# A change to a kernel

A Trainium2 kernel in raw Bass. Each change is traced through the code before it is run; then its result is given, and at the end why.

## The inputs

From the reference program:

~~~python
D_MODEL = 1024
BATCH = 1
SEQ = 512
DEPTH = 2
CHUNK = 64
N_EVEN = (DEPTH + 1) // 2
N_ODD = DEPTH // 2
GLA_HEADS = 4
GLA_DK = 64
GLA_DV = 128
GLA_GATE_RANK = 16
GLA_TAU = 16.0
SWA_Q_HEADS = 8
SWA_KV_HEADS = 2
SWA_HEAD_DIM = 64
SWA_WINDOW = 128
SWA_WINDOW_CHUNKS = SWA_WINDOW // CHUNK
ROPE_THETA = 10000.0
GDN_HEADS = 8
GDN_DK = 128
GDN_DV = 128
CONV_K = 4
CONV_CH = 2 * GDN_HEADS * GDN_DK + GDN_HEADS * GDN_DV
D_FF = ((8 * D_MODEL + 3 * 256 - 1) // (3 * 256)) * 256
ALPHA = (2 * DEPTH) ** 0.25
BETA_INIT = (8 * DEPTH) ** -0.25
LN_EPS = 1e-5
RMS_EPS = 1e-6
EVEN_WIDTHS = (GLA_HEADS * GLA_DK, GLA_HEADS * GLA_DK, GLA_HEADS * GLA_DV, GLA_GATE_RANK,
               GLA_HEADS * GLA_DV, SWA_Q_HEADS * SWA_HEAD_DIM, SWA_KV_HEADS * SWA_HEAD_DIM,
               SWA_KV_HEADS * SWA_HEAD_DIM)
EVEN_IN = sum(EVEN_WIDTHS)
EVEN_MIX = GLA_HEADS * GLA_DV + SWA_Q_HEADS * SWA_HEAD_DIM
ODD_WIDTHS = (CONV_CH, GDN_HEADS, GDN_HEADS, GDN_HEADS * GDN_DV)
def setup_inputs(seed: int = 0) -> dict:
    key = jax.random.key(seed)
    ks = jax.random.split(key, 24)
    f32 = jnp.float32
    nrm = lambda kk, shape, scale: jax.random.normal(kk, shape, f32) * scale
    dt0 = jnp.exp(jax.random.uniform(ks[10], (N_ODD, GDN_HEADS), f32, math.log(1e-3), math.log(1e-1)))
    return {
        'x': nrm(ks[0], (BATCH, SEQ, D_MODEL), 1.0),
        'ev_w_in': nrm(ks[1], (N_EVEN, D_MODEL, EVEN_IN), D_MODEL ** -0.5),
        'ev_gla_w_a2': nrm(ks[2], (N_EVEN, GLA_GATE_RANK, GLA_HEADS * GLA_DK), GLA_GATE_RANK ** -0.5),
        'ev_gla_b_a': nrm(ks[3], (N_EVEN, GLA_HEADS * GLA_DK), 0.1),
        'ev_gla_norm_g': 1.0 + nrm(ks[4], (N_EVEN, GLA_HEADS * GLA_DV), 0.02),
        'ev_swa_sinks': nrm(ks[5], (N_EVEN, SWA_Q_HEADS), 1.0),
        'ev_w_out': nrm(ks[6], (N_EVEN, EVEN_MIX, D_MODEL), BETA_INIT * EVEN_MIX ** -0.5),
        'od_w_in': nrm(ks[7], (N_ODD, D_MODEL, ODD_IN), D_MODEL ** -0.5),
        'od_conv_w': nrm(ks[8], (N_ODD, CONV_K, CONV_CH), CONV_K ** -0.5),
        'od_a_log': jnp.log(jax.random.uniform(ks[9], (N_ODD, GDN_HEADS), f32, 1.0, 16.0)),
        'od_dt_bias': dt0 + jnp.log(-jnp.expm1(-dt0)),
        'od_norm_g': 1.0 + nrm(ks[11], (N_ODD, GDN_DV), 0.02),
        'od_w_out': nrm(ks[12], (N_ODD, ODD_MIX, D_MODEL), BETA_INIT * ODD_MIX ** -0.5),
        'ffn_w_gate': nrm(ks[13], (DEPTH, D_MODEL, D_FF), D_MODEL ** -0.5),
        'ffn_w_up': nrm(ks[14], (DEPTH, D_MODEL, D_FF), D_MODEL ** -0.5),
        'ffn_w_down': nrm(ks[15], (DEPTH, D_FF, D_MODEL), BETA_INIT * D_FF ** -0.5),
        'ln1_g': 1.0 + nrm(ks[16], (DEPTH, D_MODEL), 0.02),
        'ln1_b': nrm(ks[17], (DEPTH, D_MODEL), 0.02),
        'ln2_g': 1.0 + nrm(ks[18], (DEPTH, D_MODEL), 0.02),
        'ln2_b': nrm(ks[19], (DEPTH, D_MODEL), 0.02),
    }
def setup_inputs(seed=0):
    import zlib
    import numpy as np
    out = dict(_drawn_inputs(seed))
    spreads = {}
    factors = {'ev_gla_w_a2': 3.332,
     'ev_gla_b_a': 8.0,
     'ev_gla_norm_g': 8.0,
     'ev_swa_sinks': 8.0,
     'od_norm_g': 67.017}
    for name, (base, spread) in spreads.items():
        noise = np.random.default_rng([zlib.crc32(name.encode()), seed]).standard_normal(out[name].shape)
        drawn = base * np.exp(spread * noise) if base else spread * noise
        out[name] = jnp.asarray(drawn.astype(out[name].dtype))
    for name, factor in factors.items():
        out[name] = (out[name] * factor).astype(out[name].dtype)
    return out
~~~

## The kernel

This version passes the check below. Parts that the changes do not touch are left out, as marked.

~~~python
from contextlib import ExitStack
import numpy as np
import concourse.bass as bass
from concourse import mybir
F32 = mybir.dt.float32
F32R = mybir.dt.float32r
I32 = mybir.dt.int32
ALU = mybir.AluOpType
ACT = mybir.ActivationFunctionType
AX = mybir.AxisListType.X
P = 128
D = 1024
SEQ = 512
NT = SEQ // P
KD = D // P
CH = 64
NC = SEQ // CH
# ... lines 18 to 22 left out
GH, GDK, GDV, GRANK, TAU = 4, 64, 128, 16, 16.0
# ... lines 24 to 30 left out
GK0 = GQ0 + GH * GDK
GV0 = GK0 + GH * GDK
GA0 = GV0 + GH * GDV
GR0 = GA0 + GRANK
SQ0 = GR0 + GH * GDV
SKV0 = SQ0 + QH * HD
OQ0, OK0, OV0 = 0, D, 2 * D
BA0 = CONV_CH
OG0 = BA0 + 2 * GDN_H
WCOLS = 2048
LEVELS = (32, 64)
# ... lines 42 to 49 stand in the diff
    eye32 = (i[:, None] % SB == j[None, :]).astype(np.float32)
    neg32 = np.where(j[None, :] < i[:, None] % SB, 0.0, NEG).astype(np.float32)
    own32 = (i[:, None] // SB == np.arange(P // SB)[None, :]).astype(np.float32)
    spans = []
    for lv in LEVELS:
        last = i // (2 * lv) * (2 * lv) + lv - 1
        lo, hi = np.minimum(i, last), np.maximum(i, last)
        spans.append(((i[:, None] > lo[None, :]) & (i[:, None] <= hi[None, :])).astype(np.float32))
    small = np.concatenate([own32, ones32, eye32, neg32] + spans, 1)
    inv = np.float32(10000.0) ** (-np.arange(RH, dtype=np.float32) / np.float32(RH))
    ang = np.arange(SEQ, dtype=np.float32)[:, None] * inv[None, :]
    rope = np.stack([np.cos(ang), np.sin(ang)], 1).astype(np.float32)
    rope = rope.reshape(NT, P, 2 * RH).transpose(1, 0, 2).reshape(P, -1)
    keep = np.broadcast_to((np.arange(SEQ) % CH != 0).astype(np.float32), (P, SEQ))
    return {
        "c_eye": np.eye(P, dtype=np.float32),
        "c_upto": upto,
        "c_odd": np.ascontiguousarray(np.concatenate([(neg_t == 0.0).astype(np.float32), neg_t], 1)),
        "c_rope": np.ascontiguousarray(rope),
        "c_keep": np.ascontiguousarray(keep),
        "c_small": np.ascontiguousarray(small),
    }
def weight_plan(A):
# ... lines 73 to 94 left out
    add_tm(("gv",), ev, KD, GV0, 512)
    add_tm(("gr",), ev, KD, GR0, 512)
    for half in range(2):
        add_tm(("mix", 0, half), A["ev_w_out"][0], KD, half * 512, 512)
    ffn(0)
    for part, c0 in ((1, OK0), (0, OQ0), (2, OV0)):
        for n in range(0, KD, 2):
            add(("conv", part * KD + n), od, 0, KD, c0 + n * P, 256)
    for half in range(2):
        add_tm(("og", half), od, KD, OG0 + half * 512, 512)
    for half in range(2):
        add_tm(("mix", 1, half), A["od_w_out"][0], KD, half * 512, 512)
# ... lines 107 to 109 left out
ROWS32_AT = 8
GRAM_FROM, QGRAM_FROM = 2, 11
BLOCKS_AT, ROWS_FROM = 12, 13
CONV_ORDER = [part * KD + n for part in (1, 0, 2) for n in range(KD)]
# ... lines 114 to 121 stand in the diff
    tiles = range(NT)
    def ln(i):
        u.extend(("xT", i, k) for k in range(KD))
    def ffn(layer):
# ... lines 126 to 128 left out
            u.extend(("down", layer, half, t) for t in tiles)
    u += [("sq", t) for t in tiles] + [("skv", t) for t in tiles] + [("const", 0), ("const", 1)]
    u += [("gq", 0), ("gq", 1), ("gk", 0), ("gk", 1), ("ga",)]
    for t in tiles:
# ... lines 133 to 143 stand in the diff
    ln(2)
    for i, n in enumerate(CONV_ORDER):
        u.append(("conv", n))
        if i == 1:
            u.append(("ba_fm",))
# ... lines 149 to 158 left out
    for t in tiles:
        def filler(place):
            return [FILLERS[t, place]] if (t, place) in FILLERS else []
        def both(*names):
            return [(name, t, hg) for name in names for hg in range(2)]
# ... lines 164 to 172 stand in the diff
        u += both("o", "u") if t else both("u", "o")
        u += both("kv") if t < NT - 1 else []
    u += TAIL_FILLERS[1] + [("oT", 1, NT - 1, 0), ("oT", 1, NT - 1, 1)]
    u += [("mix", 1, half, t) for half in range(2) for t in tiles if ("mix", 1, half, t) not in FILLED]
    ln(3)
    ffn(1)
# ... lines 179 to 185 stand in the diff
        elif key == FILLERS[0, -1]:
            ring, turn = [0, 1, 2, 3, 6, 7, 4, 5], 0
        if key in held:
            b = held[key]
# ... lines 190 to 195 left out
def trunk_kernel(nc, A, out):
# ... lines 197 to 203 left out
    with ctx:
        base = (nc.sbuf_base + 63) // 64 * 64
        here = [base]
        def sb(name, shape, dt=F32, at=None):
            size = (int(np.prod(shape[1:])) * 4 + 31) // 32 * 32
            off = here[0] if at is None else at
            if at is None:
                here[0] += size
            assert off + size <= nc.sbuf_usable_end, (name, off + size)
            return nc.alloc_sbuf_tensor_at(name, shape, dt, offset=off)
# ... lines 214 to 254 left out
        g_mu = sb("g_mu", [P, GH])
        g_var = sb("g_var", [P, GH])
        ARENA = here[0]
        q_pad = sb("q_pad", [P, GH, SEQ])
        g_q = sb("g_q", [P, 2, SEQ])
        g_k = sb("g_k", [P, 2, SEQ])
# ... lines 261 to 263 left out
        g_v = sb("g_v", [P, NT, GH * GDV])
        g_r_at = here[0]
        g_r = sb("g_r", [P, NT, GH * GDV])
        warm = sb("warm", [P, SEQ], F32R, at=g_r_at)
        g_ga = sb("g_ga", [P, SEQ])
        g_a2 = sb("g_a2", [P, GH * GDK])
# ... lines 270 to 278 stand in the diff
        s_v = sb("s_v", [P, NT, KVH * HD])
        s_vsh = sb("s_vsh", [P, NT, KVH * HD])
        s_qT = sb("s_qT", [P, QH // 2, SEQ])
        s_kT = sb("s_kT", [P, 2 * KVH, CH + SEQ])
# ... lines 283 to 297 left out
        qkv = sb("qkv", [P, 3 * KD, SEQ])
# ... lines 299 to 308 left out
        ba_fm = sb("ba_fm", [P, SEQ], at=here[0])
# ... lines 310 to 347 left out
        def bank(key):
            return banks[slot[key][0]]
        def full(e, key):
            if e is nc.vector or e is nc.scalar:
                e.drain()
            e.wait_ge(bank_full[slot[key][0]], slot[key][1] + 1)
        def taken(e, key):
            e.wait_ge(bank_taken[slot[key][0]], slot[key][1] + 1)
        def take(ins, key):
            ins.then_inc(bank_taken[slot[key][0]], 1)
# ... lines 358 to 370 left out
        def low_part_there(e, i, k):
            e.wait_ge(s[("x_lo_even", "x_lo_odd")[k % 2]], KD // 2 * i + k // 2 + 1)
# ... lines 373 to 412 left out
        tile_cols = [slice(t * P, (t + 1) * P) for t in range(NT)]
# ... lines 414 to 516 left out
        def _(pool):
# ... lines 518 to 522 left out
            def low_parts(i):
                for k in range(1, KD, 2):
                    pool.wait_ge(s["x_hi_ready"], KD * i + k + 1)
# ... lines 526 to 529 left out
            pool.memset(s_kT[:, :, 0:CH], 0.0).then_inc(zeroed, 1)
            pool.memset(q_pad[:, :, :], 0.0).then_inc(zeroed, 1)
            pool.memset(g_at[:, :, :], 0.0).then_inc(zeroed, 1)
# ... lines 533 to 619 left out
        def _(act):
            steps = [0]
            split = [0]
            def link(ins):
                steps[0] += 1
                ins.then_inc(s["act_step"], 1)
                act.wait_ge(s["act_step"], steps[0])
# ... lines 627 to 636 left out
            def round_x(i):
                for k in range(KD):
                    taken(act, ("xT", i, k))
                    act.activation(x_hi[:, k, :], f_ab[:, k % 4, :], ACT.Copy).then_inc(s["x_hi_ready"], 1)
# ... lines 641 to 648 left out
                    act.activation(x_hi[:, 4 * i:4 * i + 4, tile_cols[t]], fm4(("oT", layer, t, i)),
                                   ACT.Copy).then_inc(s["o_hi_ready"], 1)
# ... lines 651 to 672 left out
            def round_first(k):
                act.wait_ge(x_fm_landed[k], 16)
                act.activation(x_hi[:, k, :], x_fm[:, k, :], ACT.Copy).then_inc(s["x_hi_ready"], 1)
# ... lines 676 to 691 left out
            act.dma_start(s_vsh[CH:P, :, :], s_v[0:CH, :, :]).then_inc(s["sv_shifted"], 16)
            act.dma_start(s_vsh[0:CH, 1:NT, :], s_v[CH:P, 0:NT - 1, :]).then_inc(s["sv_shifted"], 16)
# ... lines 694 to 702 left out
            take(act.activation(g_ga[:, :], bank(("ga",))[:, :], ACT.Copy), ("ga",))
            split_to(first_block[("gv",)] + 1)
            for t in range(NT):
                full(act, ("qT", t))
                take(act.activation(s_qT[:, :, tile_cols[t]], fm4(("qT", t)), ACT.Copy), ("qT", t))
                full(act, ("kT", t))
                take(act.activation(s_kT[:, :, CH + t * P:CH + (t + 1) * P], fm4(("kT", t)), ACT.Copy), ("kT", t))
# ... lines 710 to 718 left out
            split_to(first_block[("gr",)])
            for t in range(NT):
                full(act, ("gv", t))
                take(act.activation(g_v[:, t, :], bank(("gv", t))[:, :], ACT.Copy), ("gv", t))
            split_to(first_block[("gr",)] + 1)
            for t in range(NT):
                full(act, ("kd", t))
                take(act.activation(g_kdt[:, :, :], bank(("kd", t))[:, 0:2 * P].rearrange("p (k n) -> p k n", k=2),
                                    ACT.Copy), ("kd", t))
                for g in range(KVH):
# ... lines 729 to 742 stand in the diff
                   .then_inc(s["o_rstd"], 1)
                if t:
                    round_o(0, t - 1)
            round_o(0, NT - 1)
            split_to(first_block[("mix", 0, 1)])
            full(act, ("mix", 0, 0, NT - 1))
# ... lines 749 to 753 left out
            split_to(first_block[("conv", KD)])
            layer_norm(2)
            split_to(first_block[("conv", KD)] + 1)
# ... lines 757 to 761 left out
            def silu_conv(i):
                n = CONV_ORDER[i]
                taken(act, ("conv", n))
                act.activation(qkv[:, n, :], conv_acc(i), ACT.Silu).then_inc(s["conv_silu"], 1)
            for i, n in enumerate(CONV_ORDER):
                split_to(first_block[("conv", n - n % 2)] + 1)
                full(act, ("conv", n))
                act.activation(conv_acc(i), bank(("conv", n))[:, :], ACT.Copy,
# ... lines 770 to 794 left out
                if i == BLOCKS_AT:
                    act.wait_ge(s["a32_out"], 16)
                    act.wait_ge(s["x_affine"], 4 * NT)
                    for q in range(P // SB):
                        rows = slice(q * SB, (q + 1) * SB)
# ... lines 800 to 815 left out
            def filler(t, place):
                name = FILLERS.get((t, place))
                if name is not None and name[0] == "og":
                    full(act, name)
                    take(act.activation(gate_s[:, name[2], name[1] * 512:(name[1] + 1) * 512], bank(name)[:, :],
                                        ACT.Silu), name)
# ... lines 822 to 876 left out
        def _(dve):
            steps = [0]
            def link(ins):
                steps[0] += 1
                ins.then_inc(s["dve_step"], 1)
                dve.wait_ge(s["dve_step"], steps[0])
            def k4(key):
                return bank(key)[:, :].rearrange("p (k n) -> p k n", k=4)
            def across(col, n):
                return col.unsqueeze(2).broadcast_to([col.shape[0], col.shape[1], n])
            def over_heads(mat, heads):
                return mat.unsqueeze(1).broadcast_to([mat.shape[0], heads, mat.shape[1]])
            def round_x(i):
                gcol = 32 * ((i + 1) % 2) + 8 * ((i - 1) // 2)
                def low(k):
                    dve.wait_ge(s["x_hi_ready"], KD * i + k + 1)
# ... lines 893 to 903 left out
            def round_o(layer, t):
                for i in range(2):
                    dve.wait_ge(s["o_hi_ready"], 2 * (NT * layer + t) + i + 1)
                    cols = x_hi[:, 4 * i:4 * i + 4, tile_cols[t]].bitcast(F32)
                    take(dve.tensor_tensor(x_lo[:, 4 * i:4 * i + 4, tile_cols[t]], k4(("oT", layer, t, i)), cols,
                                           ALU.subtract), ("oT", layer, t, i))
# ... lines 910 to 941 left out
            def add_sublayer(i, group, layer, half, t):
                key = (group, layer, half, t)
                if i > 1:
                    dve.wait_ge(s["x_affine"], 2 * NT * (i - 2) + 2 * (t + 1))
                else:
                    dve.wait_ge(s["x_landed"], 16)
                full(dve, key)
                cols = x_tm[:, t, half * 512:(half + 1) * 512]
                take(dve.scalar_tensor_tensor(cols, cols, ALPHA, bank(key)[:, :], ALU.mult, ALU.add), key)
                taken(dve, key)
                dve.bn_stats(stats[:, t, half, :], cols).then_inc(s["half_stats"], 1)
# ... lines 953 to 964 left out
            for k in range(KD):
# ... lines 966 to 970 left out
                dve.wait_ge(s["x_hi_ready"], k + 1)
# ... lines 972 to 1016 left out
            for n in range(2):
                bv = g_B[:, n, :].rearrange("p (c l) -> p c l", l=CH)
                ins = dve.tensor_tensor(s_p[:, n, :].rearrange("p (c l) -> p c l", l=CH),
                                        bv[:, :, CH - 1:CH].broadcast_to([P, NC, CH]), bv, ALU.subtract)
# ... lines 1021 to 1023 left out
            for e in range(2):
                rows = slice(e * GDK, (e + 1) * GDK)
                dve.tensor_tensor(q_pad[rows, e:GH:2, :], g_q[rows, :, :], g_e[rows, :, :], ALU.mult)\
# ... lines 1027 to 1029 left out
            dve.tensor_tensor(g_kd[:, :, :], g_k[:, :, :], s_p[:, :, :], ALU.mult).then_inc(s["k_decayed"], 1)
            dve.wait_ge(s["g_exp"], 3)
            dve.tensor_tensor(g_k[:, :, :], g_k[:, :, :], s_p[:, :, :], ALU.mult).then_inc(s["k_gated"], 1)
            def heads4(ap):
                return ap.rearrange("p (h n) -> p h n", h=4)
            for t in range(NT):
                for g in range(KVH):
                    key = ("score", t, g)
                    hs = slice(4 * g, 4 * g + 4)
                    full(dve, key)
                    if t == 0:
                        link(dve.memset(k4(key)[0:CH, :, 0:CH], NEG))
                    link(dve.tensor_reduce(s_max[:, hs], k4(key), AX, ALU.max))
                    link(dve.scalar_tensor_tensor(s_max[:, hs], s_max[:, hs], HD ** -0.5, sinks[:, hs],
                                                  ALU.mult, ALU.max))
                    take(dve.scalar_tensor_tensor(heads4(s_p[:, g, :]), k4(key), HD ** -0.5,
                                                  across(s_max[:, hs], P), ALU.mult, ALU.subtract), key)
# ... lines 1047 to 1054 stand in the diff
                    v = 2 * t + c
                    for h in range(GH):
                        rows = slice((h % 2) * GDK, (h % 2 + 1) * GDK)
                        col = (2 * t + c + 1) * CH - 1
                        ins = dve.scalar_tensor_tensor(
                            g_S[rows, (v + 1) % 2, h // 2, :], g_S[rows, v % 2, h // 2, :],
                            g_e[rows, h // 2, col:col + 1], bank(key)[rows, h * GDV:(h + 1) * GDV],
# ... lines 1062 to 1064 left out
                for g in range(KVH):
                    hs = slice(4 * g, 4 * g + 4)
# ... lines 1067 to 1070 left out
                key = ("gout", t)
                full(dve, key)
                og = heads4(o_tm[:, t % 2, 0:512])
                link(dve.tensor_reduce(g_mu[:, :], k4(key), AX, ALU.add))
                link(dve.tensor_scalar(g_mu[:, :], g_mu[:, :], 1.0 / GDV, None, ALU.mult))
                take(dve.tensor_tensor(og, k4(key), across(g_mu[:, :], GDV), ALU.subtract), key)
# ... lines 1077 to 1082 left out
                link(dve.tensor_tensor(og, og, across(g_var[:, :], GDV), ALU.mult))
                dve.wait_ge(s["gr_ready"], t + 1)
                dve.tensor_tensor(o_tm[:, t % 2, 0:512], o_tm[:, t % 2, 0:512], g_r[:, t, :], ALU.mult)\
                   .then_inc(s["o_even"], 1)
                key = ("sout", t)
                full(dve, key)
                take(dve.tensor_tensor(o_tm[:, t % 2, 512:D].rearrange("p (h n) -> p h n", h=QH),
                                       bank(key)[:, :].rearrange("p (h n) -> p h n", h=QH),
                                       across(s_den[:, :], HD), ALU.mult), key)
                if t:
                    round_o(0, t - 1)
# ... lines 1094 to 1099 stand in the diff
            layer_norm(2, "down", 0)
            round_x(2)
            low_part_there(dve, 2, KD - 2)
            low_part_there(dve, 2, KD - 1)
# ... lines 1104 to 1106 left out
            def bank16(key):
                return bank(key)[:, :].rearrange("p (m c) -> p m c", c=SB)
            def square_sums(name, which):
                for j in range(2):
                    full(dve, (name, j))
                    tmp = GA[:, 0:4, :].rearrange("p a b -> p (a b)").rearrange("p (m c) -> p m c", c=SB)
                    link(dve.tensor_tensor(tmp, bank16((name, j)), over_heads(o_eye32[:, :], TH // 2), ALU.mult))
# ... lines 1114 to 1123 left out
            rows_in, at, spent = {i: [] for i in range(len(CONV_ORDER))}, ROWS_FROM, 0
# ... lines 1125 to 1132 left out
            for i, n in enumerate(CONV_ORDER):
# ... lines 1134 to 1146 left out
                    take(dve.tensor_copy(ba_fm[:, :], bank(("ba_fm",))[:, :]), ("ba_fm",))
# ... lines 1148 to 1162 left out
                if i == DECAY_AT:
                    full(dve, ("decay",))
                    dve.tensor_copy(dec_rows[:, :], bank(("decay",))[0:TH, 4 * TH:4 * TH + P]).then_inc(s["dec_rows_ready"], 1)
# ... lines 1166 to 1226 left out
            def filler(t, place):
                name = FILLERS.get((t, place))
                if name is not None and name[0] == "mix":
                    add_sublayer(3, *name)
            dve.wait_ge(s["x_affine"], 4 * NT)
            for t in range(NT):
                H = range(2)
# ... lines 1234 to 1264 left out
                for hg in H:
                    full(dve, ("qk", t, hg))
                    dve.wait_ge(s["gt_exp"], 2 * t + hg + 1)
                    take(dve.tensor_tensor(GT[:, hsl[hg], :], k4(("qk", t, hg)), GT[:, hsl[hg], :], ALU.mult),
                         ("qk", t, hg))
                filler(t, 1)
# ... lines 1271 to 1273 left out
                def state_part(hg):
                    key = ("kS", t, hg)
                    full(dve, key)
                    for h in range(4 * hg, 4 * hg + 4):
                        vt = qkv[:, 2 * KD + h, tile_cols[t]]
                        ins = dve.scalar_tensor_tensor(vt, k4(key)[:, h % 4, :], nbexp[:, t, h:h + 1], vt,
# ... lines 1280 to 1283 left out
                key = ("m1", t, 64)
# ... lines 1285 to 1288 left out
                    state_part(1)
                    round_o(1, t - 1)
                taken(dve, ("kTM", t, 1))
                for hg in H if t < NT - 1 else ():
# ... lines 1293 to 1299 stand in the diff
                    take(dve.tensor_tensor(OO[:, hsl[hg], :], k4(key), across(rq[:, t, hsl[hg]], P),
                                           ALU.mult), key)
                for hg in H if t < NT - 1 else ():
                    key = ("kv", t, hg)
                    full(dve, key)
                    if t == 0:
                        take(dve.tensor_copy(ST[:, hsl[hg], :], k4(key)), key)
                        continue
                    for h in range(4 * hg, 4 * hg + 4):
                        ins = dve.scalar_tensor_tensor(ST[:, h, :], ST[:, h, :], edl[:, h:h + 1],
                                                       k4(key)[:, h % 4, :], ALU.mult, ALU.add)
                    take(ins, key)
# ... lines 1312 to 1317 stand in the diff
            layer_norm(3, "mix", 1)
            round_x(3)
            ffn(1)
            layer_norm(4, "down", 1)
        @block_.tensor
        def _(pe):
            def fill(key):
                b, nth = slot[key]
                if nth:
                    pe.wait_ge(bank_taken[b], nth)
                return bank(key)
            def done(ins, key):
                ins.then_inc(bank_full[slot[key][0]], 1)
# ... lines 1331 to 1334 left out
            def weights_there(b, kk):
                nk, n = blocks[b][2], len(pieces(b))
                if kk % (nk // n) == 0:
                    low_weights(pe, b, kk // (nk // n))
            def weights(b, kk, c0, width):
                n = blocks[b][3]
                at_ = kk * n + c0
                return tuple(w[:, b % 2, at_:at_ + width] for w in (w_hi, w_lo))
            def xcols(k, cols):
                return x_hi[:, k, cols], x_lo[:, k, cols]
            def hcols(k, cols):
                return h_hi[:, k, cols], h_lo[:, k, cols]
# ... lines 1347 to 1359 stand in the diff
                        done(ins, keys[n])
            def few_columns(key, w):
                ps = fill(key)
                quarters = P // SB
                for j, x in enumerate((x_hi, x_lo)):
                    for k in range(KD):
                        q = k % quarters
                        ins = pe.matmul(ps[q * SB:(q + 1) * SB, :], w[:, k, :], x[:, k, :].bitcast(F32),
                                        start=j == 0 and k < quarters, stop=j == 1 and k >= KD - quarters,
                                        skip_group_check=True)
                done(ins, key)
            def tm_group(name, wait_k, src=xcols, kt=KD, in_turn=False, tiles=range(NT), pair_last=False):
                b = first_block[name]
                while b < NB and blocks[b][0] == name:
# ... lines 1374 to 1376 left out
                    steps = [(kk, t) for kk in range(nk) for t in tiles]
                    if in_turn and k0 + nk == kt:
                        steps = [(kk, t) for t in tiles for kk in range(nk)]
                    waited = -1
                    for kk, t in steps:
                        if kk > waited:
                            weights_there(b, kk)
# ... lines 1384 to 1408 left out
            def tile_of(key, k0=0, k1=KD):
                b = first_block[key[:-1]]
                if key[0] == "mix" and k0 == 0:
                    for i in range(2):
                        taken(pe, ("oT", key[1], key[-1], i))
                ps = fill(key) if k0 == 0 else bank(key)
                for k in range(k0, k1):
                    weights_there(b + k // 4, k % 4)
                    ins = mm3(ps[:, :], xcols(k, tile_cols[key[-1]]), weights(b + k // 4, k % 4, 0, 512),
                              k == 0, k == KD - 1)
                if k1 == KD:
                    done(ins, key)
            def filler(t, place, k0=0, k1=KD):
                if (t, place) in FILLERS:
                    tile_of(FILLERS[t, place], k0, k1)
# ... lines 1424 to 1431 left out
            def turn_o(layer, t):
                for i in range(2):
                    if layer == 0:
                        pe.wait_ge(s["o_even"], t + 1)
                        taken(pe, ("sout", t))
                    else:
                        pe.wait_ge(s["o_odd"], 2 * t + i + 1)
                    ps = fill(("oT", layer, t, i))
                    for j in range(4):
                        k = 4 * i + j
                        src = o_tm[:, t % 2, k * P:(k + 1) * P] if layer == 0 else OO[:, k, :]
                        ins = pe.transpose(ps[:, j * P:(j + 1) * P], src, eye[:, :])
                    done(ins, ("oT", layer, t, i))
# ... lines 1445 to 1448 left out
                    tiles = [t for t in range(NT) if ("mix", layer, half, t) not in FILLED]
                    tm_group(("mix", layer, half), have, in_turn=half == 1, tiles=tiles)
                turn_x(2 * layer + 1)
            def ffn(layer):
                for f in range(0, KF, 2):
                    fresh = 2 * layer + 1 if f == 0 else None
# ... lines 1455 to 1469 left out
            for i, (src, n) in enumerate(((vec_rows, 66), (conv_rows, 96))):
                ps = fill(("const", i))
                done(pe.transpose(ps[:, 0:n], src[0:n, :], eye[0:n, 0:n]), ("const", i))
# ... lines 1473 to 1475 left out
            for t in range(NT):
                ps = fill(("qT", t))
# ... lines 1478 to 1480 left out
                done(ins, ("qT", t))
                ps = fill(("kT", t))
# ... lines 1483 to 1485 left out
                done(ins, ("kT", t))
            taken(pe, ("ga",))
            for n in range(2):
                ps = fill(("a2", n))
                done(pe.matmul(ps[:, :], g_a2[:, n * P:(n + 1) * P], g_ga[:, :], start=True, stop=True), ("a2", n))
            tm_group(("gv",), no_wait)
            pe.wait_ge(s["k_gated"], 1)
            pe.wait_ge(s["k_decayed"], 1)
            pe.wait_ge(s["q_gated"], 2)
# ... lines 1495 to 1501 stand in the diff
                for h in range(GH):
                    pe.matmul(ps[rows, h * GDV:(h + 1) * GDV], q_pad[:, h, cols], g_S[:, c, h // 2, :],
                              start=h == 0, stop=False, skip_group_check=True)
            def chunk_state(t, c):
                rows = slice(c * CH, (c + 1) * CH)
                ps = fill(("gstate", t, c))
                for h in range(GH):
                    dims = slice(h % 2 * GDK, (h % 2 + 1) * GDK)
                    ins = pe.matmul(ps[dims, h * GDV:(h + 1) * GDV], g_kdt[rows, h // 2, dims],
                                    g_v[rows, t, h * GDV:(h + 1) * GDV], start=True, stop=True)
                done(ins, ("gstate", t, c))
            for t in range(NT):
                for g in range(KVH):
                    ps = fill(("score", t, g))
                    for hh in range(4):
                        h = 4 * g + hh
                        for c in range(2):
                            chunk = 2 * t + c
                            ins = pe.matmul(ps[c * CH:(c + 1) * CH, hh * P:(hh + 1) * P],
                                            s_qT[:, h // 2, chunk * CH:(chunk + 1) * CH],
                                            s_kT[:, 2 * g + h % 2, chunk * CH:chunk * CH + 2 * CH],
                                            start=True, stop=True)
                    done(ins, ("score", t, g))
                ps = fill(("kd", t))
# ... lines 1526 to 1538 stand in the diff
                    taken(pe, ("gstate", t - 1, 1))
                across_chunks(t, 0, go, True)
                chunk_state(t, 1)
                taken(pe, ("gstate", t, 0))
# ... lines 1543 to 1550 stand in the diff
                    ps = fill(("probT", t, g))
# ... lines 1552 to 1557 stand in the diff
                    for hh in range(4):
                        h = 4 * g + hh
                        for c in range(2):
                            vals = s_vsh if c == 0 else s_v
                            ins = pe.matmul(ps[c * CH:(c + 1) * CH, h * HD:(h + 1) * HD],
# ... lines 1563 to 1573 stand in the diff
            def own_products(name, n0, i0, h):
                pe.wait_ge(s["conv_silu"], i0 + h + 1)
                for t in range(NT):
                    ps = fill((name, t // 2)) if h == 0 and t % 2 == 0 else bank((name, t // 2))
                    col = (t % 2 * GDN_H + h) * SB
                    for q in range(P // SB):
                        own = qkv[:, n0 + h, t * P + q * SB:t * P + (q + 1) * SB]
                        ins = pe.matmul(ps[q * SB:(q + 1) * SB, col:col + SB], own, own, start=True, stop=True)
                    if t % 2 and h == KD - 1:
                        done(ins, (name, t // 2))
            fm_block(first_block[("conv", KD)], [("conv", KD), ("conv", KD + 1)], fresh=2)
            for i, n in enumerate(CONV_ORDER):
                b = first_block[("conv", n - n % 2)]
                if i >= 2:
                    ps = fill(("conv", n))
                    for k in range(KD):
                        if n % 2 == 0:
                            weights_there(b, k)
                        ins = mm3(ps[:, :], weights(b, k, (n % 2) * P, P), xcols(k, ALL), k == 0, k == KD - 1)
                    done(ins, ("conv", n))
                if i == 1:
                    pe.wait_ge(s["ba_landed"], 16)
                    few_columns(("ba_fm",), ba_w)
                if i == 2:
                    taken(pe, ("ba_fm",))
                    ps = fill(("ba",))
# ... lines 1600 to 1624 left out
            def per_head(key, fn):
                ps = fill(key)
                for q in range(4):
                    ins = fn(ps[:, q * P:(q + 1) * P], 4 * key[-1] + q)
                done(ins, key)
            def mul(o, a, b_):
                return pe.matmul(o, a, b_, start=True, stop=True)
            for t in range(NT):
                tc_ = tile_cols[t]
                H = range(2)
# ... lines 1635 to 1637 left out
                def grams():
                    for lv in LEVELS:
                        ps = fill(("gram", t, lv))
                        for h in range(GDN_H):
                            for q in range(1, P // lv, 2):
                                ins = mul(ps[q * lv:(q + 1) * lv, h * lv:(h + 1) * lv], own_cols(KD + h, q, lv),
                                          own_cols(KD + h, q - 1, lv))
                        done(ins, ("gram", t, lv))
                def small_product():
                    taken(pe, ("gram", t, 32))
                    pe.wait_ge(s["blocks_landed"], 64 * (t + 1))
                    ps = fill(("m1", t, 32))
                    for h in range(GDN_H):
                        for q in (0, 2):
                            rows = slice((q + 1) * SB, (q + 2) * SB)
                            ins = mul(ps[q * SB:(q + 1) * SB, h * SB:(h + 1) * SB], G_small[rows, h, :],
                                      blocks_in[rows, h, 1, :])
                    done(ins, ("m1", t, 32))
                def small_blocks():
                    taken(pe, ("m1", t, 32))
                    ps = fill(("ds", t, 32))
                    for h in range(GDN_H):
                        for q in (0, 2):
                            rows = slice(q * SB, (q + 1) * SB)
                            ins = mul(ps[rows, h * SB:(h + 1) * SB], blocks_in[rows, h, 0, :], M_small[rows, h, :])
                    done(ins, ("ds", t, 32))
                grams()
# ... lines 1665 to 1670 stand in the diff
                for hg in H:
# ... lines 1672 to 1682 stand in the diff
                    filler(t, 2, 0, 2)
                    small_blocks()
                    filler(t, 2, 2, 4)
                for hg in H if t else ():
                    taken(pe, ("kv", t - 1, hg))
                    per_head(("kS", t, hg), lambda o, h: mul(o, qkv[:, KD + h, tc_], ST[:, h, :]))
                taken(pe, ("ds", t, 32))
                taken(pe, ("gram", t, 64))
                ps = fill(("m1", t, 64))
                for h in range(GDN_H):
                    ins = mul(ps[0:HALF, h * HALF:(h + 1) * HALF], G_large[:, h, :], SS[HALF:P, h, HALF:P])
                done(ins, ("m1", t, 64))
                ps = fill(("tt", t))
                for h in range(GDN_H):
# ... lines 1697 to 1703 stand in the diff
                taken(pe, ("tt", t))
                ps = fill(("ds", t, 64))
                for h in range(GDN_H):
                    ins = mul(ps[0:HALF, h * HALF:(h + 1) * HALF], T_upper[:, h, :], M_large[:, h, :])
                done(ins, ("ds", t, 64))
                if t:
                    pe.wait_ge(s["q_decayed"], 2 * t)
                    for hg in H:
                        ps = fill(("o", t, hg))
                        for q in range(4):
                            pe.matmul(ps[:, q * P:(q + 1) * P], qkv[:, 4 * hg + q, tc_], ST[:, 4 * hg + q, :],
                                      start=q == 0, stop=False, skip_group_check=True)
                filler(t, 2, 6, 7)
                taken(pe, ("ds", t, 64))
                for hg in H:
                    taken(pe, ("vTM", t, hg))
                    if t:
# ... lines 1721 to 1727 stand in the diff
                    ps = bank(("o", t, hg)) if t else fill(("o", t, hg))
                    for q in range(4):
                        h = 4 * hg + q
                        ins = pe.matmul(ps[:, q * P:(q + 1) * P], GT[:, h, :], EE[:, h, :],
                                        start=t == 0 and q == 0, stop=q == 3, skip_group_check=True)
                    done(ins, ("o", t, hg))
# ... lines 1734 to 1739 stand in the diff
            mix_and_norm(1)
            ffn(1)
_INS = ["x", "ev_w_in", "ev_gla_w_a2", "ev_gla_b_a", "ev_gla_norm_g", "ev_swa_sinks", "ev_w_out", "od_w_in",
        "od_conv_w", "od_a_log", "od_dt_bias", "od_norm_g", "od_w_out", "ffn_w_gate", "ffn_w_up", "ffn_w_down",
        "ln1_g", "ln1_b", "ln2_g", "ln2_b"]
def kernel(**inputs):
# ... lines 1746 to 1749 left out
    given = {n: np.ascontiguousarray(inputs[n]) for n in _INS}
    given.update(shape_constants())
    given["x_fm"] = np.ascontiguousarray(given["x"][0].T)
# ... lines 1753 to 1759 left out
~~~

## The check

Each version is built for the chip and then run in the instruction-level simulator with its race detector on. The run must end, and the outputs must be finite and agree with the reference within bounds. A version can fail by a data race, a semaphore race, a deadlock, NaN or inf, wrong values, a read of memory that it has not written, or a refusal by the build. The simulator fills memory that was never written with NaN and refuses most reads of bytes that still belong to an earlier tile.

## Change 1, to the kernel above

~~~diff
--- before.py
+++ after.py
@@ -42,8 +42,7 @@
 SB = 32
 def shape_constants():
     i = np.arange(P)
-    same = (i[:, None] // CH) == (i[None, :] // CH)
-    upto = (same & (i[:, None] <= i[None, :])).astype(np.float32)
+    upto = (i[:, None] % CH <= np.arange(CH)[None, :]).astype(np.float32)
     neg_t = np.where(i[:, None] <= i[None, :], 0.0, NEG).astype(np.float32)
     j = np.arange(SB)
     ones32 = (i[:, None] // SB == i[None, :] // SB).astype(np.float32)
@@ -114,8 +113,10 @@
 FILLERS = {(0, -1): ("og", 0, 0), (0, 0): ("og", 0, 1), (0, 1): ("og", 0, 2), (0, 2): ("og", 0, 3),
            (1, 1): ("og", 1, 0), (1, 3): ("og", 1, 1), (2, 1): ("og", 1, 2), (2, 3): ("og", 1, 3),
            (3, 1): ("mix", 1, 0, 0), (3, 3): ("mix", 1, 0, 1)}
-TAIL_FILLERS = {0: [("mix", 0, 0, 0), ("mix", 0, 0, 1)], 1: [("mix", 1, 0, 2)]}
-FILLED = set(FILLERS.values()) | set(TAIL_FILLERS[0]) | set(TAIL_FILLERS[1])
+EVEN_FILLERS = [[("gr", 0), ("gr", 1)], [("gr", 2)], [("gr", 3)], [("mix", 0, 0, 0)]]
+TAIL_FILLERS = {0: [("mix", 0, 0, 1)], 1: [("mix", 1, 0, 2)]}
+LAST_FILLERS = {0: [("mix", 0, 0, 2)], 1: []}
+FILLED = set(FILLERS.values()) | set(EVEN_FILLERS[-1]) | set(TAIL_FILLERS[0] + TAIL_FILLERS[1] + LAST_FILLERS[0])
 OG_ORDER = [FILLERS[k] for k in sorted(FILLERS) if FILLERS[k][0] == "og"]
 def unit_plan():
     u = []
@@ -133,11 +134,12 @@
         u += [("qT", t), ("kT", t)]
     u += [("a2", 0), ("a2", 1)] + [("gv", t) for t in tiles]
     for t in tiles:
-        u += [("score", t, 0), ("score", t, 1), ("kd", t), ("gr", t), ("gattn", t), ("gstate", t, 0), ("gout", t),
-              ("gstate", t, 1), ("probT", t, 0), ("probT", t, 1), ("sout", t)]
+        u += [("score", t, 0), ("score", t, 1), ("kd", t)] + EVEN_FILLERS[t]
+        u += [("gattn", t), ("gstate", t, 0), ("gout", t), ("gstate", t, 1), ("probT", t, 0), ("probT", t, 1)]
         if t:
             u += [("oT", 0, t - 1, 0), ("oT", 0, t - 1, 1)]
-    u += TAIL_FILLERS[0] + [("oT", 0, NT - 1, 0), ("oT", 0, NT - 1, 1)]
+        u += [("sout", t)]
+    u += TAIL_FILLERS[0] + [("oT", 0, NT - 1, 0), ("oT", 0, NT - 1, 1)] + LAST_FILLERS[0]
     u += [("mix", 0, half, t) for half in range(2) for t in tiles if ("mix", 0, half, t) not in FILLED]
     ln(1)
     ffn(0)
@@ -164,9 +166,9 @@
         gram = [("gram", t, 32), ("gram", t, 64)]
         m1, ds = [("m1", t, 32)], [("ds", t, 32)]
         if t == 0:
-            u += filler(-1) + gram + both("kTM", "vTM") + filler(0) + both("qk") + filler(1) + m1 + filler(2) + ds
+            u += filler(-1) + gram + both("kTM") + filler(0) + both("vTM", "qk") + filler(1) + m1 + filler(2) + ds
         else:
-            u += gram + both("kTM", "vTM") + m1 + ds + both("qk") + filler(1) + both("kS")
+            u += gram + both("kTM", "vTM") + m1 + both("qk") + ds + filler(1) + both("kS")
         u += [("m1", t, 64), ("tt", t)] + filler(3)
         u += [("oT", 1, t - 1, 0), ("oT", 1, t - 1, 1)] if t else []
         u += [("ds", t, 64)]
@@ -179,7 +181,7 @@
     held = {(name, j): 6 + j for name in ("gr32", "qg32") for j in range(2)}
     uses, slots, turn, ring = [0] * 8, {}, 0, list(range(8))
     for key in u:
-        if key == ("conv", CONV_ORDER[0]):
+        if key == ("ba_fm",):
             ring, turn = list(range(6)), 0
         elif key == ("conv", CONV_ORDER[BLOCKS_AT]):
             ring, turn = list(range(4)), 0
@@ -270,9 +272,9 @@
         ga_w = sb("ga_w", [P, KD, SB])
         g_keep = sb("g_keep", [P, SEQ])
         g_norm = sb("g_norm", [P, GH * GDV])
-        g_at = sb("g_at", [P, GH, P])
+        g_at = sb("g_at", [P, GH, CH])
         g_kdt = sb("g_kdt", [P, 2, P])
-        upto = sb("upto", [P, P])
+        upto = sb("upto", [P, CH])
         g_S = sb("g_S", [P, 2, 2, GDV])
         rope = sb("rope", [P, NT, 2, RH])
         r_tmp = sb("r_tmp", [P, 4, QH, RH])
@@ -729,14 +731,16 @@
                     act.wait_ge(s["s_shift"], KVH * t + g + 1)
                     act.activation(s_snk[:, 4 * g:4 * g + 4], s_snk[:, 4 * g:4 * g + 4], ACT.Exp)
                     act.activation(s_p[:, g, :], s_p[:, g, :], ACT.Exp).then_inc(s["s_prob"], 1)
-                full(act, ("gr", t))
-                take(act.activation(g_r[:, t, :], bank(("gr", t))[:, :], ACT.Silu), ("gr", t))
-                if t == NT - 1:
+                for key in EVEN_FILLERS[t]:
+                    if key[0] == "gr":
+                        full(act, key)
+                        take(act.activation(g_r[:, key[1], :], bank(key)[:, :], ACT.Silu), key)
+                if t == NT - 2:
                     split_to(first_block[("mix", 0, 0)])
                 for g in range(KVH):
                     full(act, ("probT", t, g))
                     take(act.activation(s_pT[:, g, :], bank(("probT", t, g))[:, :], ACT.Copy), ("probT", t, g))
-                if t == NT - 1:
+                if t == NT - 2:
                     split_to(first_block[("mix", 0, 0)] + 1)
                 act.wait_ge(s["o_var"], t + 1)
                 act.activation(g_var[:, :], g_var[:, :], ACT.Sqrt, scale=1.0 / GDV, bias=eps[:, 0:1])\
@@ -1047,8 +1051,11 @@
                     dve.tensor_tensor(s_snk[:, hs], sinks[:, hs], s_max[:, hs], ALU.subtract)\
                        .then_inc(s["s_shift"], 1)
                 full(dve, ("gattn", t))
-                take(dve.copy_predicated(g_at[:, :, :], over_heads(upto[:, :].bitcast(I32), GH), k4(("gattn", t))),
-                     ("gattn", t))
+                take(dve.copy_predicated(g_at[:, :, :], over_heads(upto[:, :].bitcast(I32), GH),
+                                         bank(("gattn", t))[:, 0:GH * CH].rearrange("p (h n) -> p h n", h=GH)), ("gattn", t))
+                for key in EVEN_FILLERS[t]:
+                    if key[0] == "mix":
+                        add_sublayer(1, *key)
                 for c in range(2):
                     key = ("gstate", t, c)
                     full(dve, key)
@@ -1094,6 +1101,8 @@
             for key in TAIL_FILLERS[0]:
                 add_sublayer(1, *key)
             round_o(0, NT - 1)
+            for key in LAST_FILLERS[0]:
+                add_sublayer(1, *key)
             layer_norm(1, "mix", 0)
             round_x(1)
             ffn(0)
@@ -1293,7 +1302,6 @@
                     hs = hsl[hg]
                     dve.tensor_tensor(KH[:, hs, :], KH[:, hs, :], across(to_end[:, t, hs], P), ALU.mult)\
                        .then_inc(s["kd_ready"], 1)
-                filler(t, 3)
                 for hg in H:
                     key = ("o", t, hg)
                     full(dve, key)
@@ -1312,6 +1320,7 @@
             out_square_sum(NT - 1)
             for hg in range(2):
                 out_scale(NT - 1, hg)
+            filler(NT - 1, 3)
             for key in TAIL_FILLERS[1]:
                 add_sublayer(3, *key)
             round_o(1, NT - 1)
@@ -1347,13 +1356,25 @@
             ALL = slice(0, SEQ)
             def fm_block(b, keys, fresh=None, width=P):
                 steps = [(n, k) for n in range(len(keys)) for k in range(KD)]
+                for k in range(KD) if fresh is not None else ():
+                    weights_there(b, k)
+                    pe.wait_ge(s["x_hi_ready"], KD * fresh + k + 1)
+                    x = xcols(k, ALL)
+                    for n in range(len(keys)):
+                        ps = fill(keys[n]) if k == 0 else bank(keys[n])
+                        w = weights(b, k, n * P, P)
+                        pe.matmul(ps[:, :], w[0], x[0], start=k == 0, stop=False)
+                        pe.matmul(ps[:, :], w[1], x[0], start=False, stop=False)
+                    low_part_there(pe, fresh, k)
+                    for n in range(len(keys)):
+                        ins = pe.matmul(bank(keys[n])[:, :], weights(b, k, n * P, P)[0], x[1], start=False, stop=k == KD - 1)
+                        if k == KD - 1:
+                            done(ins, keys[n])
                 if fresh is not None:
-                    steps = [(n, k) for k in range(KD) for n in range(len(keys))]
+                    return
                 for n, k in steps:
                     if n == 0:
                         weights_there(b, k)
-                    if fresh is not None and n == 0:
-                        low_part_there(pe, fresh, k)
                     ps = fill(keys[n]) if k == 0 else bank(keys[n])
                     ins = mm3(ps[:, :], weights(b, k, n * P, P), xcols(k, ALL), k == 0, k == KD - 1)
                     if k == KD - 1:
@@ -1495,7 +1516,6 @@
             pe.wait_ge(s["sv_shifted"], 32)
             taken(pe, ("kT", NT - 1))
             taken(pe, ("qT", NT - 1))
-            taken(pe, ("gv", NT - 1))
             def across_chunks(t, c, ps, start):
                 rows = slice(c * CH, (c + 1) * CH)
                 cols = slice(t * P + c * CH, t * P + (c + 1) * CH)
@@ -1526,13 +1546,18 @@
                 for n in range(2):
                     ins = pe.transpose(ps[:, n * P:(n + 1) * P], g_kd[:, n, tile_cols[t]], eye[:, :])
                 done(ins, ("kd", t))
-                tile_of(("gr", t))
+                for key in EVEN_FILLERS[t]:
+                    tile_of(key)
                 ps = fill(("gattn", t))
                 for h in range(GH):
-                    ins = pe.matmul(ps[:, h * P:(h + 1) * P], g_k[:, h // 2, tile_cols[t]],
-                                    q_pad[:, h, tile_cols[t]], start=True, stop=True)
+                    for c in range(2):
+                        cols = slice(t * P + c * CH, t * P + (c + 1) * CH)
+                        ins = pe.matmul(ps[c * CH:(c + 1) * CH, h * CH:(h + 1) * CH], g_k[:, h // 2, cols],
+                                        q_pad[:, h, cols], start=True, stop=True)
                 done(ins, ("gattn", t))
                 taken(pe, ("kd", t))
+                if t == 0:
+                    taken(pe, ("gv", NT - 1))
                 chunk_state(t, 0)
                 go = fill(("gout", t))
                 if t:
@@ -1543,8 +1568,10 @@
                 across_chunks(t, 1, go, True)
                 taken(pe, ("gattn", t))
                 for h in range(GH):
-                    ins = pe.matmul(go[:, h * GDV:(h + 1) * GDV], g_at[:, h, :], g_v[:, t, h * GDV:(h + 1) * GDV],
-                                    start=False, stop=h == GH - 1, skip_group_check=True)
+                    for c in range(2):
+                        rows = slice(c * CH, (c + 1) * CH)
+                        ins = pe.matmul(go[rows, h * GDV:(h + 1) * GDV], g_at[rows, h, :], g_v[rows, t, h * GDV:(h + 1) * GDV],
+                                        start=False, stop=h == GH - 1, skip_group_check=True)
                 done(ins, ("gout", t))
                 for g in range(KVH):
                     pe.wait_ge(s["s_prob"], KVH * t + g + 1)
@@ -1552,6 +1579,8 @@
                     for j in range(4):
                         ins = pe.transpose(ps[:, j * P:(j + 1) * P], s_p[:, g, j * P:(j + 1) * P], eye[:, :])
                     done(ins, ("probT", t, g))
+                if t:
+                    turn_o(0, t - 1)
                 ps = fill(("sout", t))
                 for g in range(KVH):
                     taken(pe, ("probT", t, g))
@@ -1563,11 +1592,11 @@
                                             s_pT[:, g, hh * P + c * CH:hh * P + (c + 1) * CH],
                                             vals[:, t, g * HD:(g + 1) * HD], start=True, stop=True)
                 done(ins, ("sout", t))
-                if t:
-                    turn_o(0, t - 1)
             for key in TAIL_FILLERS[0]:
                 tile_of(key)
             turn_o(0, NT - 1)
+            for key in LAST_FILLERS[0]:
+                tile_of(key)
             mix_and_norm(0)
             ffn(0)
             turn_x(2)
@@ -1665,6 +1694,7 @@
                 for hg in H:
                     per_head(("kTM", t, hg), lambda o, h: pe.transpose(o, qkv[:, KD + h, tc_], eye[:, :]))
                 filler(t, -1, 4, 8)
+                filler(t, 0)
                 if t == 0:
                     pe.wait_ge(s["conv_silu"], len(CONV_ORDER))
                     pe.wait_ge(s["t_blk_ready"], 1)
@@ -1672,11 +1702,10 @@
                     per_head(("vTM", t, hg), lambda o, h: pe.transpose(o, qkv[:, 2 * KD + h, tc_], eye[:, :]))
                 if t:
                     small_product()
-                filler(t, 0)
+                for hg in H:
+                    per_head(("qk", t, hg), lambda o, h: mul(o, qkv[:, KD + h, tc_], qkv[:, h, tc_]))
                 if t:
                     small_blocks()
-                for hg in H:
-                    per_head(("qk", t, hg), lambda o, h: mul(o, qkv[:, KD + h, tc_], qkv[:, h, tc_]))
                 filler(t, 1)
                 if t == 0:
                     small_product()
@@ -1697,7 +1726,8 @@
                     ins = pe.transpose(ps[0:HALF, h * HALF:(h + 1) * HALF], SS[0:HALF, h, 0:HALF], eye[0:HALF, 0:HALF])
                 done(ins, ("tt", t))
                 filler(t, 2, 4, 6)
-                filler(t, 3, 0, 6)
+                held = (0, 6, 8) if t < NT - 1 else (0, 3, 5)
+                filler(t, 3, *held[0:2])
                 if t:
                     turn_o(1, t - 1)
                 taken(pe, ("m1", t, 64))
@@ -1721,7 +1751,7 @@
                         taken(pe, ("kS", t, hg))
                     per_head(("u", t, hg), lambda o, h: mul(o, SS[:, h, :], qkv[:, 2 * KD + h, tc_]))
                 filler(t, 2, 7, 8)
-                filler(t, 3, 6, 8)
+                filler(t, 3, *held[1:3])
                 for hg in H:
                     taken(pe, ("u", t, hg))
                     taken(pe, ("qk", t, hg))
@@ -1734,6 +1764,7 @@
                 for hg in H if t < NT - 1 else ():
                     pe.wait_ge(s["kd_ready"], 2 * t + hg + 1)
                     per_head(("kv", t, hg), lambda o, h: mul(o, KH[:, h, :], EE[:, h, :]))
+            filler(NT - 1, 3, 5, 8)
             for key in TAIL_FILLERS[1]:
                 tile_of(key)
             turn_o(1, NT - 1)
~~~

### Trace

1. The diff, hunk by hunk.
- `upto` becomes [128, 64]: `i % CH <= arange(CH)`.
- `EVEN_FILLERS`, `TAIL_FILLERS`, `LAST_FILLERS` and `FILLED` are redefined. The unit order of the even loop changes (gr early, oT before sout).
- Odd unit order: og(0,1) goes before vTM, qk before ds.
- The six-bank ring starts at `("ba_fm",)` instead of the first conv.
- `g_at` is [P,4,64] and `upto` [P,64], so later arena addresses fall.
- ACT: gr comes per filler list, and the mix splits move to t=2.
- DVE: 64-wide predicated copy, new add_sublayer sites, `filler(t, 3)` moved to the end.
- PE: split `fm_block` for fresh x, moved gv wait, chunked gattn and g_at products, turn_o before sout, reordered odd products, mix(1,0,1) cut into 0-3, 3-5, 5-8.

2. Does the chunked mask give the same attention? gattn now writes `ps[c*CH:(c+1)*CH, h*CH:(h+1)*CH]` with keys on partitions and queries of the same chunk on columns. For partition 70 (c=1, local 6), the mask admits columns j >= 6, which is key <= query. The old mask had the same chunk test. `bank[:, 0:256]` viewed as h=4, n=64 matches the columns h*64. All 128 partitions and 256 columns are written before the copy. Entries never copied stay at the pool memset zero, and the mask is the same for every t. This closes.

3. Are the g_at products legal and accumulated correctly? `g_at[rows, h, :]` is K=64, M=64, and `g_v[rows, t, ...]` starts at the same partition, 0 or 64. The output `go[rows, h*128...]` is [64,128]. `across_chunks` runs for c=0 and c=1 with `start=h == 0`, each clearing its own two quadrants and then setting bits on all 512 columns. The later `start=False` products therefore add. At t=0, c=0 the call is also made, outside `if t:`. The skill's PSUM page warns of collisions between row tiles in one bank × quadrant. Among the `g_at` products, row tile 0 writes only partitions 0-63 and row tile 64 only 64-127, so their two row tiles never meet in one quadrant. The earlier full-height products (K=128) do write 64-127 too, but in another tiling mode than the K=64 products, and the page's measured collision is between row tiles of one tiling mode.

4. Can `g_at` be overwritten while read? DVE writes tile t+1 after `full(dve, ("gattn", t + 1))`, which PE signals after issuing gout t. The skill's TensorE page has matmuls completing in order, so it closes.

5. Even bank order. PE order at t: score, score, kd, fillers, gattn, gstate0, gout, gstate1, probT×2, oT×2, sout. The unit list has the same order. Numbering units: sq/skv/const 0-9, gq/gk/ga 10-14, qT/kT 15-22, a2 23-24, gv 25-28, t=0 29-40, t=1 41-53, t=2 54-66, t=3 67-79. Each fill waits on the unit eight before.
- gr1 (33) waits for gv0, taken by ACT before kd.
- gstate(0,1) (37) waits for score(0,0), taken by DVE.
- At t=1, gr2 (44) waits for gout 0 (36); DVE takes that without needing t=1.
- gstate(2,0) (59) waits for oT(0,0,0) (51). DVE takes it in round_o(0,0) after sout 1, which PE issued as unit 53. ACT's round_o needs only `o_var` 2 and the full oT.
- At t=3, mix(0,0,0) (70) waits for probT(2,0) (62), taken by ACT.
No cycle is found.

6. Is x overwritten before gr reads it? `round_o(0, t)` writes `x_hi[..., tile_cols[t]]`. gr0 and gr1 run at t=0, gr2 at t=1, gr3 at t=2. oT(0,0) is first issued at t=1 and oT(0,2) at t=3. Every gr read now precedes its overwrite by more than before.

7. Is mix(0,0,0) ready at PE t=3? `tile_of` waits `taken(pe, ("oT", 0, 0, i))`, satisfied by DVE at t=1. ACT splits mix blocks 0 and 1 at t=2, after taking gr3, the last reader of the two gr slots. Leaving the splits at t=3 would have put the second one after ACT's wait for probT 3, which PE issues only after this mix, so the move is needed. The low-weight producer and the block release are in left-out lines. ACT's remaining `split_to` for mix(0,1) stays after `round_o(0, NT - 1)`, and mix(0,0,3) needs only that round. DVE reaches `add_sublayer(1, mix...)` after gattn 3, which PE issues after the mix, so the result arrives. `half_stats` order over half 0 is still tiles 0,1,2,3.

8. oT before sout. `turn_o(0, t-1)` needs `o_even` >= t and sout t-1 taken, both from DVE iteration t-1. DVE's next write to the same `o_tm` slot comes at t+1, after `round_o(0, t-1)`, which waited on the transposes through `o_hi_ready`. The old sout-oT order is not needed by any printed wait. LAST mix(0,0,2) needs oT(0,2), taken in DVE iteration 3; unit order and PE order agree.

9. gv wait. `g_v` is first read in `chunk_state(0, 0)`; `taken(pe, ("gv", NT - 1))` is placed just before it. `across_chunks` reads only q_pad and g_S. Closed.
gr1's g_r slice: its reader's `gr_ready` increment is left out, but keys resolve through `slot`, and gr order 0..3 is kept.

10. Fresh `fm_block`. For each k it waits `x_hi_ready >= KD*fresh+k+1`, the count DVE's `low` uses. It issues w_hi·x_hi and w_lo·x_hi for both keys, then waits for the low part and issues w_hi·x_lo. At k=0 `start` is true only on the first product per bank; stop and done come at k=7. Same three products, two different banks, so the zero regions do not meet. The `fill` now precedes the low wait; its bank's holder is an xT or older unit, which needs no later PE work in the printed lines.

11. Ring move. With six-bank mode starting at ba_fm, do conv 0 or 1 share bank 0 with ba_fm, so that DVE might wait for ba_fm before taking conv 1? Count: t=3 ends at 79; tail 1, oT 2, last 1, remaining mix 5 give 89; xT 8 gives 97; D_FF = 2816, KF = 22, so gate and up 44 and down 8 give 149 (their list is partly left out); xT(2) 149-156. conv 0 is 157, bank 5; conv 1 is 158, bank 6. ba_fm takes bank 0, last held by xT(2,3). No sharing. gr32 on bank 6 waits for conv 1's take, and own products start at i >= 2. Closed on that count.

12. Odd t=0. PE: kTM, og(0,1), vTM, qk, og(0,2), m1, og(0,3), ds; the list agrees. Ring [0,1,2,3,6,7,4,5]: og1 is in bank 7, and ds(0,32) waits for its take by ACT. og1 needs only x and the weights og0 already used. ACT's calls to `filler` are left out, but nothing printed makes og1's take depend on ds.

13. Odd t >= 1. qk now precedes ds. At t=1 qk0 reuses kv(0,1), taken by DVE; ds reuses gram(1,64); og(1,1) at place 3 reuses qk0, taken once `gt_exp` arrives. qk reads raw k and q columns, present since `conv_silu` 24, and moving it earlier cannot pass q decay of its own tile, whose PE reader is later.

14. mix(1,0,1). Pieces 0-3, 3-5, 5-8 cover all eight k once, in order; k=4 selects the second block. Its bank is next used by TAIL mix(1,0,2), eight units on (oT×2, ds, o×2, u×2 between). PE issues piece 5-8 first, and DVE takes it after out_scale(3), which depends only on o. At t=1,2 the place-3 key is og, a no-op on DVE, so dropping the call loses nothing. DVE order mix 0, 1, 2 holds.

15. Weighing. No fault follows from the printed lines. The riskiest new access is mix(0,0,0) at t=3, reading overwritten x_hi and early-split weights; `taken(pe, ("oT", ...))` and the t=2 splits close it apart from the left-out low-weight code. The remaining risk is in unseen release counts and arena overlays. The forecast is that this version ends and agrees with the reference.

Verdict before the run: it passes the check (chance of passing: 86 in 100).

### Result

The version passed the check.

## Why change 1 passed

A near version deadlocked:

~~~text
DeadlockException: Deadlock detected!
simulate(): machine quiescent with 29 timeline(s) still parked — deadlock:
  core 0 I-1293: parked on SemWait { wait: SyncWait { sync_type: semaphore, id: 106, ant_name: Some("bank_full6"), wait_mode: sem_ge_imm, wait_value: Some(10), wait_reg: None }, receive_overhead_ns: 8 }
  core 0 I-206: parked on SemWait { wait: SyncWait { sync_type: semaphore, id: 143, ant_name: Some("w_lo_ready"), wait_mode: sem_ge_imm, wait_value: Some(22), wait_reg: None }, receive_overhead_ns: 0 }
[cut]
~~~

From that version to this one:

~~~diff
--- before.py
+++ after.py
@@ -1054,4 +1054,7 @@
                 take(dve.copy_predicated(g_at[:, :, :], over_heads(upto[:, :].bitcast(I32), GH),
                                          bank(("gattn", t))[:, 0:GH * CH].rearrange("p (h n) -> p h n", h=GH)), ("gattn", t))
+                for key in EVEN_FILLERS[t]:
+                    if key[0] == "mix":
+                        add_sublayer(1, *key)
                 for c in range(2):
                     key = ("gstate", t, c)
@@ -1096,5 +1099,5 @@
                 if t:
                     round_o(0, t - 1)
-            for key in EVEN_FILLERS[-1] + TAIL_FILLERS[0]:
+            for key in TAIL_FILLERS[0]:
                 add_sublayer(1, *key)
             round_o(0, NT - 1)
~~~

The place that could most easily break is the new `("mix", 0, 0, 0)` in `EVEN_FILLERS[-1]`. Recounting `unit_plan`, it is unit 70, so bank 6, ninth use. Unit 78 is `("oT", 0, 2, 1)`, tenth use of bank 6, and PE's `fill` for it waits until unit 70 is taken. PE issues that `turn_o(0, t - 1)` before `sout` of t=3.

In this version DVE calls `add_sublayer(1, *key)` right after the `gattn` copy, so the `take` comes before DVE's wait on `("sout", t)`. The mix needs only work already issued, and the chain runs on.

The near version took it after the t loop, in `EVEN_FILLERS[-1] + TAIL_FILLERS[0]`. DVE then waited for `sout` 3, PE waited in `fill` of unit 78 for DVE's take, and neither moved. The message's `bank_full6` with value 10 is exactly the fill of unit 78; the waiter is likely ACT in `round_o(0, 2)`. The park on `w_lo_ready` is likely a consequence.

The rule comes from the code: `pe.wait_ge(bank_taken[b], nth)` holds PE until the former key of the bank is taken, so the taker must not first wait for later PE work.

On a chip. No chip run of this version is shown, and a pass in the simulator leaves that open.

The trace in hindsight. Step 7 came nearest: it placed `add_sublayer` "after gattn 3" and checked that the result arrives, but not that the bank is released before DVE waits on `sout` 3. Step 5 stopped at 70 waiting for 62 and never tested 78 waiting for 70, the pair that deadlocked the near version.

Step 6 overstates: "Every gr read now precedes its overwrite by more than before". Counted in units, gr 0 (32) stands 19 before `("oT", 0, 0, 0)` (51) both before and after the change, because gr 2 enters that stretch and `sout` 1 leaves it. Only gr 1 to 3 gain units.

Steps 7, 9, 11 and 12 rested partly on left-out lines; the pass settles their doubts for the simulator.

To carry over. When a product is moved earlier in a bank-rotated PE stream, find the unit that next fills its bank, and check that the engine taking the product does so before it waits on anything PE issues after that fill.
